# A change to a kernel

A Trainium2 kernel in raw Bass. Each change is traced through the code before it is run; then its result is given, and at the end why.

## The inputs

From the reference program:

~~~python
D_MODEL = 1024
BATCH = 1
SEQ = 256
DEPTH = 1
DEC_BATCH = 8
DEC_SEQ = 8
PAST_LEN = 1024
PAGE_SIZE = 128
HEAD_DIM = 64
NSA_HEADS = D_MODEL // 128
NSA_KV_GROUPS = 2
NSA_REP = NSA_HEADS // NSA_KV_GROUPS
CMP_BLOCK = 32
CMP_STRIDE = 16
CMP_HIDDEN = 2 * HEAD_DIM
SEL_BLOCK = 64
N_SEL = 16
WINDOW = 512
DIFF_HEADS = D_MODEL // 256
DIFF_DV = 2 * HEAD_DIM
ROT_DIM = HEAD_DIM // 4
ROPE_THETA = 500000.0
N_EXPERTS = 32
TOP_K = 4
D_FF = D_MODEL
SWIGLU_LIMIT = 7.0
SWIGLU_ALPHA = 1.702
RMS_EPS = 1e-5
Q_BLOCK = 128
SEL_Q_BLOCK = 32
EXPERT_BLOCK = 128
FORCE_BONUS = 1e4
SCALE = HEAD_DIM ** -0.5
Q_NSA_W = NSA_HEADS * HEAD_DIM
KV_NSA_W = 2 * NSA_KV_GROUPS * HEAD_DIM
GATE_NSA_W = 3 * NSA_HEADS
Q_DIFF_W = DIFF_HEADS * 2 * HEAD_DIM
V_DIFF_W = DIFF_HEADS * DIFF_DV
IN_COLS = Q_NSA_W + 3 * KV_NSA_W + GATE_NSA_W + 2 * Q_DIFF_W + V_DIFF_W + 2 * D_MODEL
kernel_name = 'nsa_diffattn_gated_moe_step'
~~~

The reference program's inputs, by name, type and shape:

~~~text
x_prompt: float32 [1, 256, 1024]
x_sample: float32 [8, 8, 1024]
cache_cmp_kv: float32 [1, 80, 128, 2, 2, 64]
cache_sel_kv: float32 [1, 80, 128, 2, 2, 64]
state_win_kv: float32 [1, 8, 512, 2, 2, 64]
cache_diff_k: float32 [1, 80, 128, 4, 2, 64]
cache_diff_v: float32 [1, 80, 128, 4, 128]
page_table: int32 [8, 8]
norm_mix: float32 [1, 1024]
w_in: float32 [1, 1024, 4888]
cmp_pe: float32 [1, 2, 32, 64]
w_cmp1: float32 [1, 2, 2048, 128]
w_cmp2: float32 [1, 2, 128, 64]
diff_lambda: float32 [1, 4, 64]
diff_subln: float32 [1, 128]
w_br_nsa: float32 [1, 512, 1024]
w_br_diff: float32 [1, 512, 1024]
w_out: float32 [1, 1024, 1024]
norm_ffn: float32 [1, 1024]
w_router: float32 [1, 1024, 32]
b_router: float32 [1, 32]
w_gate_up: float32 [1, 32, 1024, 2048]
b_gate_up: float32 [1, 32, 2048]
w_down: float32 [1, 32, 1024, 1024]
b_down: float32 [1, 32, 1024]
norm_final: float32 [1024]
~~~

## The kernel

This version passes the check below. Parts that the changes do not touch are left out, as marked.

~~~python
import numpy as np
import concourse.bass as bass
from concourse import mybir
from contextlib import ExitStack
F32 = mybir.dt.float32
BF16 = mybir.dt.bfloat16
I32 = mybir.dt.int32
U32 = mybir.dt.uint32
ALU = mybir.AluOpType
ACT = mybir.ActivationFunctionType
AX = mybir.AxisListType.X
SP, POOL = mybir.EngineType.SP, mybir.EngineType.Pool
# ... lines 13 to 19 left out
PAST, PAGE = 1024, 128
NPAGE = PAST // PAGE
NPOOL = (5 * NB * NPAGE + 3) // 4
# ... lines 23 to 81 left out
    d["over"] = np.tile(np.arange(NBLK_OVER), (128, 1))
# ... lines 83 to 96 left out
class Steps:
    def __init__(self, eng, own, primed=()):
        self.eng, self.default, self.base, self.last = eng, own, {}, None
# ... lines 100 to 105 left out
    def own(self):
        sem, n = self.last
        self.eng.wait_ge(sem, self.base.get(sem.name, 0) + n)
    def enter(self, i, per, first=0):
        self.start, self.per = dict(self.n), per
        self.base = {s: i * k - first * k if first else i * k for s, k in per.items()}
# ... lines 112 to 118 left out
def build(nc, io, const_a, at_a, const_b, at_b):
    ctx = ExitStack()
    with ctx:
        sem = lambda name: ctx.enter_context(nc.semaphore(name))
        arena = ctx.enter_context(nc.sbuf_tensor("arena", [128, 53200], F32))
# ... lines 124 to 137 left out
        sel_raw = at(0, 2, NPAGE, 256)
        win_raw = at(4096, 2, WIN // PAGE, 256)
        dv_raw = [[at(6144 + 512 * j, 512) for j in range(NPAGE)],
                  [at(34304 + 512 * j if j < NPAGE - 1 else 30720, 512) for j in range(NPAGE)]]
# ... lines 142 to 155 left out
        dk_raw = at(26624, NPAGE, 512)
# ... lines 157 to 178 left out
        cmp_raw = alloc(NPAGE, 256)
# ... lines 180 to 188 left out
        ptab = alloc(NB * NPAGE)[0:1, :].bitcast(I32)
# ... lines 190 to 199 left out
        def load(eng, name, dst, src, **kw):
# ... lines 201 to 203 left out
            eng.dma_start(dst, src, **kw).then_inc(loaded[name][0], 16)
        def arrived(eng, name):
            eng.wait_ge(loaded[name][0], loaded[name][1])
        stored = sem("stored")
        n_stored = 0
# ... lines 209 to 223 left out
        gate_full, gate_out, gate_stored = sem("gate_full"), sem("gate_out"), [sem(f"gate_stored{k}") for k in range(2)]
        s_full, nmx_ready, e_ready, p_ready = (sem(n) for n in ("s_full", "nmx_ready", "e_ready", "p_ready"))
        pv_full, nsa_out, dif_out = sem("pv_full"), sem("nsa_out"), sem("dif_out")
# ... lines 227 to 234 left out
        STAGES = (("sel", 0), ("win", 0), ("cmp", 0), ("dif", 0), ("dif", 1), ("sel", 1), ("win", 1), ("cmp", 1))
        UNITS = [(kind, t, g) for kind, t in STAGES for g in range(2)]
# ... lines 237 to 240 left out
        def stage_groups(s):
            kind, t = STAGES[s]
# ... lines 243 to 254 left out
        def gates_stored(eng, n):
            eng.wait_ge(gate_stored[n % 2], sum(32 if gate_unit(m)[1] == 2 else 16 for m in range(n % 2, n + 1, 2)))
# ... lines 257 to 261 left out
        G_STAGE = [G_QK + len(qk_groups) + sum(stage_groups(v) for v in range(s)) for s in range(len(STAGES) + 1)]
        G_OUT = G_STAGE[-1]
        G_END = G_OUT + 2
        def out_done(eng, n, sems=tp_out):
            eng.wait_ge(sems[0], n // 2 + 1)
            if n >= 1:
                eng.wait_ge(sems[1], (n + 1) // 2)
        def pe_projection(pe, pairs, first):
            for n, (j0, j1) in enumerate(pairs):
                q = first + n
                for s, j in enumerate((j0, j1)):
# ... lines 273 to 276 left out
                            pe.wait_ge(pj_out[t], 3 * (q - 1) + s + 1)
                        for k in range(KD):
                            last = nc.tensor.matmul(bank(proj_bank(q, 2 * s + t))[:, 0:w], xnT[:, k, 128 * t:128 * t + 128],
                                                    chunk_at(j)[:, k, 0:w], start=(k == 0), stop=(k == KD - 1))
                        last.then_inc(pj_full, 1)
                if n >= 2:
                    for e in range(2):
                        pe.wait_ge(pj_out[e], 3 * (q - 1))
                for k in range(KD):
                    for s, j in enumerate((j0, j1)):
                        w = CHUNKS[j][1]
                        last = nc.tensor.matmul(bank(proj_bank(q, 4))[64 * s:64 * s + 64, 0:w], xnT[:, k, 256:NTOK],
                                                chunk_at(j)[:, k, 0:w], start=(k == 0), stop=(k == KD - 1))
                last.then_inc(pj_full, 1)
        PAIRS_OF_SEQ = NB // 2
        place_in = [sem(f"place_in{k}") for k in range(8)]
        cmp_in, cmp_turned = [sem(f"cmp_half{k}") for k in range(2)], sem("cmp_turned")
        sel_in = place_in[4:8]
        dk_in = [sem(f"dk_in{k}") for k in range(2)]
        win_in = [sem(f"win_in{k}") for k in range(2)]
        dv_in = [sem(f"dv_in{k}") for k in range(4)]
        l_tp, l_out = sem("l_tp"), [sem("l_out_act"), sem("l_out_dve")]
        l_hid, l_gelu = sem("l_hid"), sem("l_gelu")
        l_cur = sem("l_cur")
        l_sc, l_cmp = sem("l_sc"), sem("l_cmp")
        l_nmx, l_exp = sem("l_nmx"), sem("l_exp")
        l_pn, l_grp, l_sum = sem("l_pn"), sem("l_grp"), sem("l_sum")
        l_pv, l_osm = sem("l_pv"), sem("l_osm")
        l_on, l_sq, l_var, l_root, l_odn = (sem(n) for n in ("l_on", "l_sq", "l_var", "l_root", "l_odn"))
        l_act, l_dve = sem("l_act"), sem("l_dve")
        primed = [l_tp, l_out[0], l_out[1], l_sc, l_exp, l_pv]
        def past(eng, s, n):
            eng.wait_ge(s, n + 1)
        KEYW, WINW = NS + PAST, WIN + NS
        e_key, e_win = ebuf[:, 0:KEYW], ebuf[:, KEYW:KEYW + WINW]
        s_key, s_new, s_old = PS[:, 7 * 512 - KEYW:7 * 512], PS[:, 7 * 512 - KEYW:5 * 512], PS[:, 5 * 512:7 * 512]
        s_win = PS[:, 3 * 512:3 * 512 + WINW]
        hidden_at = (bank(2)[:, 0:4 * NCC], bank(3)[:, 0:4 * NCC])
        s_cmp, grouped = bank(2)[:, 256:256 + NCC], bank(2)[:, 320:320 + NCC]
        pv_nsa = bank(2)[:, 0:192].rearrange("p (b d) -> p b d", b=3)
        pv_dif = (bank(2)[:, 192:320], bank(2)[:, 320:448])
        ptl = ptb.rearrange("p (j r) -> p j r", r=128)
        J_WIN, J_NEW, J_NEWD = 8, 12, 15
        T_BANK = (0, 1, 7)
        SCORES, EXPS, VALUES = 3, 4, 3
        SC_D0, SC_D1, SC_NSA = 1, 2, 3
        EXP_DIF, EXP_CMP, EXP_SEL, EXP_WIN = 1, 2, 3, 4
        PV_D0, PV_D1, PV_NSA = 1, 2, 3
        LOOP_GROUPS = ("kd0", "kd1", "kd2", "kd3", "kd4", "kd5", "kd6", "kd7", "kc", "sel0", "sel1", "sel2", "sel3", "win0", "pd0", "win1", "pd1", "pd2", "vc",
                       "nk0", "nk1", "ps0", "ps1", "jo", "pw", "pm", "nk2", "nk3", "nk4", "nk5", "nk6", "nk7", "o")
        LOOP_ENGINE = "ADADADAD" "A" "ADAD" "AADAAD" "ADADDAD" "AADAAAD"
        L_TP = len(LOOP_GROUPS)
        LAST_GROUPS = tuple(g for g in LOOP_GROUPS if g[:2] != "nk")
        FIRST_KEYS = tuple(range(-NPAGE, 0))
        def group_at(name, final=False):
            return (LAST_GROUPS if final else LOOP_GROUPS).index(name)
        def group_engine(n, final=False):
            if n < 0:
                return "AD".index(LOOP_ENGINE[L_TP + n])
            return "AD".index(LOOP_ENGINE[LOOP_GROUPS.index(LAST_GROUPS[n]) if final else n])
        def groups_out(e, i, n, final=False):
            first = sum(group_engine(m) == e for m in FIRST_KEYS)
            turn = sum(group_engine(m) == e for m in range(L_TP))
            if n < 0:
                return i * turn + (first - sum(group_engine(m) == e for m in range(n + 1, 0)))
            return i * turn + (first + sum(group_engine(m, final) == e for m in range(n + 1)))
        def group_out(eng, i, name, final=False):
            n = group_at(name, final)
            e = group_engine(n, final)
            past(eng, l_out[e], groups_out(e, i, n, final))
        def l_out_done(eng, i, n, final=False):
            for e in range(2):
                past(eng, l_out[e], groups_out(e, i, n, final))
        def pages_of(engine, i, b):
            return nc.values_load_multi_w_load_instructions(ptab[0:1, bass.ds(i * (2 * NPAGE) + b * NPAGE, NPAGE)], engines=(engine,),
                                                            min_val=0, max_val=NPOOL - 1)[1]
        def cmp_pages(eng, pages, i, b, these=range(NPAGE), first=False):
            cmp_d = io["cache_cmp_kv"][0].rearrange("n p c g d -> n p (c g d)")
            for pg in these:
                if b or not first:
# ... lines 357 to 362 stand in the diff
            kd_d = io["cache_diff_k"][0].rearrange("n p h c d -> n p (h c d)")
            def sel_pages(i, pages, first=False):
                if not first:
                    past(sp, l_pv, i * VALUES)
                for b in range(2):
                    for k in range(2):
                        for h in range(4):
                            sp.dma_start(sel_raw[:, b, 4 * k + h],
                                         sel_d[bass.ds(pages[b][4 * k + h], 1)].rearrange("a p n -> (a p) n")).then_inc(sel_in[2 * b + k], 16)
            def win_pages(i):
                for b in range(2):
                    sp.dma_start(win_raw[:, b], win_d[bass.ds(2 * i + b, 1)].rearrange("a (s p) n -> p (a s) n", p=128)).then_inc(win_in[b], 16)
            def dk_pages(i, b, pages, first=False):
                for pg, page in enumerate(pages):
                    if first and b:
                        past(sp, l_tp, pg + 1)
                    elif not first:
                        past(sp, l_tp, i * L_TP + (NPAGE - L_TP + group_at(f"nk{pg}" if b else f"kd{pg}") + 1))
                    sp.dma_start(dk_raw[:, pg], kd_d[bass.ds(page, 1)].rearrange("a p n -> (a p) n")).then_inc(dk_in[pg // 4], 16)
            if early:
                out_done(sp, G_QK + 14)
                dk_pages(0, 0, pages_of(SP, 0, 0), True)
                return
            pages = [pages_of(SP, 0, b) for b in range(2)]
            sp.wait_ge(gate_full, 9)
# ... lines 388 to 408 stand in the diff
                for src, dst in ((bd_raw, cur_raw), (bd_rot, cur_rot), (bd_dif, cur_dif)):
                    nc.gpsimd.tensor_copy(dst, src[:, bass.ds(2 * i, 2), :]).then_inc(l_cur, 1)
            arrived(pool, "small")
            out_done(pool, G_QK + 14)
            queries_of(0, True)
            pages = [pages_of(POOL, 0, b) for b in range(2)]
            for n in range(12):
                j, t = gate_unit(n)
                c0 = 2 * D * t + 512 * (j - 6)
                if n == 5:
                    pool.wait_ge(ph_full, 2)
                    cmp_pages(pool, pages[0], 0, 0, first=True)
                if n == 8:
                    cmp_pages(pool, pages[1], 0, 1, first=True)
                pool.wait_ge(gate_out, n + 1)
                if t < 2:
                    pool.dma_start(gate_pre[:, c0:c0 + 512], gate_stage[n % 2]).then_inc(gate_stored[n % 2], 16)
# ... lines 426 to 447 stand in the diff
            pool_moe(pool, st)
        def pe_attention(pe):
            def group_place(i, n, final=False):
                e = group_engine(n - 3, final)
                if not (isinstance(i, int) and i == 0 and n < 3 - NPAGE):
                    past(pe, l_out[e], groups_out(e, i, n - 3, final))
                return bank(T_BANK[(NPAGE + n) % 3])
            def tp(i, name, items, final=False, n=None):
                place = group_place(i, group_at(name, final) if n is None else n, final)
                for src, col in items:
                    r, c = src.shape[0], src.free_size()
                    last = nc.tensor.transpose(place[0:c, col:col + r], src, ident[0:r, 0:r])
                last.then_inc(l_tp, 1)
            def keys(pg):
                return [(dk_raw[:, pg, 128 * h:128 * h + 128], 128 * h) for h in range(4)]
            def cmp_window(c, l):
                q, half = l // 2, l % 2
                both = cmpT.rearrange("p (b m e) r n -> p b m e r n", b=2, m=4)
                return both[:, :, 2 * c:2 * c + 2, half, q % 4, q // 4:q // 4 + NCC].rearrange("p b g n -> p g b n")
            def hidden(c, l):
                last = nc.tensor.matmul(hidden_at[c], w1[:, c, l, :], cmp_window(c, l), start=(l == 0), stop=(l == CB // 2 - 1))
                if l == CB // 2 - 1:
                    last.then_inc(l_hid, 1)
            def turn(i, final):
                def group(name):
                    kind, k = name[:-1], name[-1]
                    if kind == "kd":
                        if int(k) % 4 == 0:
                            pe.wait_ge(dk_in[int(k) // 4], i * 128 + 128)
                        tp(i, name, keys(int(k)), final)
                    elif kind == "nk":
                        if final:
                            return
                        if int(k) % 4 == 0:
                            pe.wait_ge(dk_in[int(k) // 4], i * 128 + 192)
                        tp(i, name, keys(int(k)))
                    elif kind == "sel":
                        b, half = int(k) // 2, int(k) % 2
                        pe.wait_ge(sel_in[int(k)], (i + 1) * 64)
                        tp(i, name, [(sel_raw[:, b, 4 * half + h, 0:128], 128 * h) for h in range(4)], final)
                    elif kind == "win":
                        pe.wait_ge(win_in[int(k)], (i + 1) * 16)
                        tp(i, name, [(win_raw[:, int(k), h, 0:128], 128 * h) for h in range(4)], final)
                    elif kind in ("pd", "ps") and k != "2":
                        past(pe, l_exp, i * EXPS + (EXP_DIF if kind == "pd" else EXP_SEL))
                        tp(i, name, [(e_key[:, NS + 512 * int(k) + 128 * j:NS + 512 * int(k) + 128 * j + 128], 128 * j) for j in range(4)], final)
                    elif name == "pd2":
                        tp(i, name, [(ebuf[:, 0:128], 0)], final)
                    elif name == "pw":
                        past(pe, l_exp, i * EXPS + EXP_WIN)
                        tp(i, name, [(e_win[:, 128 * j:128 * j + 128], 128 * j) for j in range(4)], final)
                    elif name == "pm":
                        tp(i, name, [(ebuf[:, 0:128], 0), (e_win[:, WIN:WINW], 128), (pn, 256)], final)
                    else:
                        assert name == "o"
                        pe.wait_ge(l_odn, i + 1)
                        pe.wait_ge(l_osm, i + 1)
                        tp(i, name, [(osm, 0), (odn, 128)], final)
                def dif_scores(b):
                    for k0 in (0, 512):
                        for h in range(4):
                            last = nc.tensor.matmul(s_old[32 * h:32 * h + 32, k0:k0 + 512], cur_dif[:, b, 32 * h:32 * h + 32], kdT[:, h, k0:k0 + 512],
                                                    start=(b == 0), stop=(b == 1))
                    if b == 1:
                        for b2 in range(2):
                            for h in range(4):
                                last = nc.tensor.matmul(s_new[32 * h:32 * h + 32], cur_dif[:, b2, 32 * h:32 * h + 32], kdnT[:, h, SEQ:NTOK],
                                                        start=(b2 == 0), stop=(b2 == 1))
                    last.then_inc(l_sc, 1)
                def dif_values(b):
                    for k in range(2):
                        pe.wait_ge(dv_in[2 * b + k], i * 64 + 64)
                    for j in range(NPAGE + 1):
                        for h in range(4):
                            out = pv_dif[b][32 * h:32 * h + 32]
                            if j < NPAGE:
                                nc.tensor.matmul(out, ptl[:, j, 32 * h:32 * h + 32], dv_raw[b][j][:, 128 * h:128 * h + 128], start=(j == 0), stop=False)
                            else:
                                last = nc.tensor.matmul(out, ptl[0:NS, J_NEWD, 32 * h:32 * h + 32], proj[0:NS, 2, P_VD + 128 * h:P_VD + 128 * h + 128], start=False, stop=True)
                    last.then_inc(l_pv, 1)
                def nsa_values():
                    for br, n, j0 in ((2, WIN // PAGE, J_WIN), (1, NPAGE, 0), (0, 0, 0)):
# ... lines 530 to 545 left out
                    last.then_inc(l_pv, 1)
# ... lines 547 to 612 left out
                for pg in range(2, 6):
                    group(f"nk{pg}")
# ... lines 615 to 626 left out
            past(pe, l_pv, 0)
            for n in FIRST_KEYS:
                if n % 4 == 0:
                    pe.wait_ge(dk_in[(NPAGE + n) // 4], 64)
                tp(0, None, keys(NPAGE + n), n=n)
# ... lines 632 to 637 left out
        def l_evac(eng, st, i, name, copy, final=False, n=None):
            n = group_at(name, final) if n is None else n
            past(eng, l_tp, i * L_TP + (NPAGE + n + 1))
            done = l_out[group_engine(n, final)]
            src = bank(T_BANK[(NPAGE + n) % 3])
            s4 = src.rearrange("p (k n) -> p k n", k=4)
            if n < 0 or name[:2] in ("kd", "nk"):
                pg = NPAGE + n if n < 0 else int(name[2])
                st(copy(kdT[:, :, 128 * pg:128 * pg + 128], s4), done)
# ... lines 647 to 665 left out
            else:
                assert name == "o"
                for g in range(2):
                    d = onT[64 * g:64 * g + 64, :, bass.ds(i * 16 + SEQ, 2 * NT)].rearrange("p r (b t) -> p r b t", b=2)
# ... lines 670 to 673 left out
                d = odT[:, :, bass.ds(i * 16 + SEQ, 2 * NT)]
# ... lines 675 to 680 left out
        def first_pages(dve, st):
            dve.wait_ge(gate_full, 3)
            for pg in range(NPAGE):
                if pg % 4 == 0:
                    dve.wait_ge(cmp_in[pg // 4], 64)
                out = cmpT[:, 0:8, :, 8 * pg:8 * pg + 8].rearrange("p m r n -> p m n r")
                st(nc.vector.transpose(out, cmp_raw[:, pg].rearrange("p (m d) -> p m d", d=32)), cmp_turned)
        def act_attention(act, st):
            copy = lambda d, s: nc.scalar.activation(d, s, ACT.Copy)
            gates_stored(act, 10)
# ... lines 691 to 737 left out
        def dve_attention(dve, st):
            V = nc.vector
            before, st = st, Steps(dve, l_dve, primed)
            gates_stored(dve, 10)
            def turn_pages(i, b, cs=(0, 1), pages=range(NPAGE)):
                for pg in pages:
                    if pg % 4 == 0:
                        dve.wait_ge(cmp_in[pg // 4], i * 128 + 64 * b + 64)
                    m0, m1 = 4 * cs[0], 4 * cs[-1] + 4
                    out = cmpT[:, 8 * b + m0:8 * b + m1, :, 8 * pg:8 * pg + 8].rearrange("p m r n -> p m n r")
                    st(V.transpose(out, cmp_raw[:, pg, 32 * m0:32 * m1].rearrange("p (m d) -> p m d", d=32)), cmp_turned if 1 in cs else None)
            def turn(i, final):
# ... lines 750 to 762 left out
                newd = const("newd", NB // 2, NS)[:, bass.ds(i, 1), :].rearrange("p a n -> p (a n)")
# ... lines 764 to 799 left out
                newn = const("newn", NB // 2, NS)[:, bass.ds(i, 1), :].rearrange("p a n -> p (a n)")
# ... lines 801 to 813 left out
                past(dve, l_pv, i * VALUES + PV_D1)
# ... lines 815 to 819 left out
                gi = gS[:, bass.ds(i, 1), :].rearrange("p a b -> p (a b)")
# ... lines 821 to 829 left out
                if not final:
                    turn_pages(i + 1, 1, pages=range(4))
# ... lines 832 to 836 left out
                past(dve, l_pv, i * VALUES + PV_NSA)
# ... lines 838 to 845 left out
                if not final:
                    turn_pages(i + 1, 1, pages=range(4, NPAGE))
# ... lines 848 to 949 left out
        def m_out_done(eng, n):
            eng.wait_ge(m_out[0], n // 2 + 1)
            if n >= 1:
                eng.wait_ge(m_out[1], (n + 1) // 2)
# ... lines 954 to 957 left out
        def gate_up_weights(eng, e, c):
            eng.dma_start(gu_w[:, 2 * c:2 * c + 2, :], expert_rows(wgu[e, :, 2 * c:2 * c + 2, :], e)).then_inc(gu_in[c], 16)
        def down_weights(eng, e, u, h):
            eng.dma_start(down_w[u][h], expert_rows(wdn[e, :, h, :, :], e)).then_inc(down_in[u][h], 16)
        def sync_merge(sp):
            w_nsa = io["w_br_nsa"][0].rearrange("(g r d) n -> g d r n", g=2, r=4)
            w_dif = io["w_br_diff"][0].rearrange("(k p) n -> p k n", p=128)
            for c in range(2):
# ... lines 966 to 970 left out
                if c == 0:
                    for n in (10, 11):
                        gates_stored(sp, n)
                    past(sp, l_tp, NPAGE + (PAIRS_OF_SEQ - 1) * L_TP + group_at("kd7", True) + 1)
# ... lines 975 to 977 left out
            past(sp, l_pv, PAIRS_OF_SEQ * VALUES + (PV_D1 - VALUES))
            load(sp, "gates1", gsig[0:ROWS[1], 1], gate_pre[0:ROWS[1], 2 * D:4 * D])
            past(sp, l_pv, PAIRS_OF_SEQ * VALUES)
            load(sp, "wout", w_out, io["w_out"][0].rearrange("(k p) n -> p k n", p=128))
            past(sp, l_tp, NPAGE + (PAIRS_OF_SEQ - 1) * L_TP + len(LAST_GROUPS))
# ... lines 983 to 1006 left out
            def pair_weights(i, first, late, second):
                for c in range(4):
                    sp.wait_ge(e_used, i * 12 + (c - 7))
                    gate_up_weights(sp, first, c)
# ... lines 1011 to 1016 left out
                for h in range(2):
                    sp.wait_ge(e_used, i * 12 + (h - 3))
                    down_weights(sp, first, 0, h)
# ... lines 1020 to 1028 left out
            def pair_weights_as_freed(i, first, second):
                for c in range(4):
                    sp.wait_ge(e_used, i * 12 + (c - 7))
                    gate_up_weights(sp, first, c)
                for h in range(2):
                    sp.wait_ge(e_used, i * 12 + (h - 3))
                    down_weights(sp, first, 0, h)
# ... lines 1036 to 1043 left out
            with sp.Fori(2, FREED_PAIRS) as i:
                pair_weights_as_freed(i, bass.ds(2 * i, 1), bass.ds(2 * i + 1, 1))
                second_down(i, bass.ds(2 * i + 1, 1))
            pair_weights_as_freed(FREED_PAIRS, 2 * FREED_PAIRS, 2 * FREED_PAIRS + 1)
            with sp.Fori(FREED_PAIRS + 1, NE // 2) as i:
                pair_weights(i, bass.ds(2 * i, 1), bass.ds(2 * i - 1, 1), bass.ds(2 * i + 1, 1))
            sp.wait_ge(blocks_ready, 1)
            more = sp.value_load(novi[0:1, 0:1], min_val=0, max_val=NBLK_OVER // 2)
            expert_of = lambda at: bass.ds(sp.value_load(ebi[0:1, bass.ds(at, 1)], min_val=0, max_val=NE - 1), 1)
# ... lines 1053 to 1061 left out
            for k, t in enumerate(LAST_TILES):
# ... lines 1063 to 1065 left out
        def pool_moe(pool, st):
# ... lines 1067 to 1076 left out
            with pool.Fori(0, more + NE // 2) as i:
                for u in range(2):
                    past(pool, yb_full, i * 2 + (u + 1))
                    bias_rows(u, ohb[0:96, bass.ds(2 * i + (u + 2), 1)])
# ... lines 1081 to 1185 left out
                nc.tensor.matmul(bank(7)[:, 0:NE], nb[0:NE], dispatch_const("before")[0:NE], start=True, stop=True)
# ... lines 1187 to 1300 left out
        def act_merge(act, st):
            A = nc.scalar.activation
            for v, (t, nh) in enumerate(V3):
# ... lines 1304 to 1316 left out
            for j, t in enumerate(T_ORDER):
# ... lines 1318 to 1403 left out
        def dve_merge(dve, st):
# ... lines 1405 to 1589 left out
            op(V.tensor_tensor, etmp, nr.unsqueeze(1).to_broadcast([128, NBLK_OVER, NE]), dispatch_const("over").unsqueeze(2).to_broadcast([128, NBLK_OVER, NE]), ALU.is_le)
# ... lines 1591 to 1612 left out
            def spread_gates(st, i):
                st(V.tensor_copy(cur_tg, slot_tg[:, bass.ds(i, 1), :].rearrange("p a c -> p (a c)")))
# ... lines 1615 to 1700 left out
        def _(sp):
            def store(dst, src):
                nonlocal n_stored
                n_stored += 16
                sp.dma_start(dst, src).then_inc(stored, 16)
# ... lines 1706 to 1772 left out
        def _(pool):
# ... lines 1774 to 1778 left out
            for k, s in enumerate(primed):
# ... lines 1780 to 1782 left out
        def _(pe):
# ... lines 1784 to 1790 left out
            for k, t in enumerate(TILE_ORDER):
# ... lines 1792 to 1822 left out
            for n, (t, what) in enumerate(qk_groups):
# ... lines 1824 to 1829 left out
                if what == "kc":
                    cols = [P_SEL, P_WIN] + ([P_CMP, P_CMP + 128] if t < 2 else [])
                    tp(G_QK + n, [(proj[0:r, t, c:c + 128], r * k) for k, c in enumerate(cols)])
# ... lines 1833 to 1842 left out
            def scores(s):
                kind, t = STAGES[s]
# ... lines 1845 to 1861 left out
            def probs_t(s):
                kind, t = STAGES[s]
# ... lines 1864 to 1876 left out
            def values(s):
                kind, t = STAGES[s]
# ... lines 1879 to 1897 left out
                last.then_inc(pv_full, 1)
# ... lines 1899 to 1906 left out
            n = len(STAGES)
# ... lines 1908 to 1933 left out
        def projection_out(eng, st, q, which, copy):
            for s in range(2):
                j = PAIRS[q][s]
                eng.wait_ge(pj_full, 5 * (q % 3) + 2 * s + which + 1)
                place(copy, st, j, which, bank(proj_bank(q, 2 * s + which)), 128, which)
            eng.wait_ge(pj_full, 5 * (q % 3) + 5)
# ... lines 1940 to 1952 left out
        def qk_out(st, n, which, copy):
# ... lines 1954 to 1979 left out
            for k, (d, s) in enumerate(parts):
                st(copy(d, s), tp_out[which] if k == len(parts) - 1 else None)
        def prompt_evac(eng, st, s, which, copy):
            if s >= 1:
                eng.wait_ge(pv_full, s)
            rows = min(128, unit_keys(2 * s))
            for j in range(stage_groups(s)):
                n = G_STAGE[s] + j
                if n % 2 == which:
                    eng.wait_ge(tp_full, n + 1)
# ... lines 1990 to 1996 left out
        def _(act):
# ... lines 1998 to 2006 left out
            for k, t in enumerate(TILE_ORDER):
# ... lines 2008 to 2032 left out
            def gate_copy(n):
                t, dst = gate_unit(n)[1], gate_stage[n % 2]
                act.wait_ge(gate_full, n + 1)
                if n >= 2:
                    gates_stored(act, n - 2)
# ... lines 2038 to 2069 left out
            n = len(STAGES)
            for s in range(n + 1):
# ... lines 2072 to 2098 left out
                if s - 1 in NSA_LAST:
                    t = NSA_LAST.index(s - 1)
                    act.wait_ge(pv_full, s)
# ... lines 2102 to 2104 left out
        def _(dve):
# ... lines 2106 to 2112 left out
            for k, t in enumerate(TILE_ORDER):
# ... lines 2114 to 2119 left out
            for k, t in enumerate(TILE_ORDER):
# ... lines 2121 to 2222 left out
            n = len(STAGES)
            for s in range(n + 1):
# ... lines 2225 to 2236 left out
                if s - 1 in DIF:
                    t = DIF.index(s - 1)
                    dve.wait_ge(pv_full, s)
# ... lines 2240 to 2248 left out
_INS = ['x_prompt', 'x_sample', 'cache_cmp_kv', 'cache_sel_kv', 'state_win_kv', 'cache_diff_k', 'cache_diff_v',
# ... lines 2250 to 2265 left out
    arrays, io = {}, {}
# ... lines 2267 to 2269 left out
        io[name] = nc.dram_tensor("in_" + name, a.shape, _mybir.dt.from_np(a.dtype), kind="ExternalInput").ap()
    for name, a in (("const_a", const_a), ("const_b", const_b)):
        arrays["in_" + name] = a
        io[name] = nc.dram_tensor("in_" + name, a.shape, _mybir.dt.from_np(a.dtype), kind="ExternalInput").ap()
    for name, shape in _OUTS:
        io[name] = nc.dram_tensor("out_" + name, shape, F32, kind="ExternalOutput").ap()
# ... lines 2276 to 2278 left out
~~~

## The check

Each version is built for the chip and then run in the instruction-level simulator with its race detector on. The run must end, and the outputs must be finite and agree with the reference within bounds. A version can fail by a data race, a semaphore race, a deadlock, NaN or inf, wrong values, a read of memory that it has not written, or a refusal by the build. The simulator fills memory that was never written with NaN and refuses most reads of bytes that still belong to an earlier tile.

## Change 1, to the kernel above

~~~diff
--- before.py
+++ after.py
@@ -357,6 +357,12 @@
                     eng.wait_ge(cmp_turned, i * 16 + (8 * b - 7 + pg) if not first else pg + 1)
                 eng.dma_start(cmp_raw[:, pg],
                               cmp_d[bass.ds(pages[pg], 1)].rearrange("a (k r) n -> (a r) k n", r=4)).then_inc(cmp_in[pg // 4], 16)
+        vd_d = io["cache_diff_v"][0].rearrange("n p h e -> n p (h e)")
+        def value_pages(eng, pages, i, b, first=False):
+            for pg, page in enumerate(pages):
+                if pg == 0 and not first:
+                    past(eng, l_pv, i * VALUES + ((PV_D1 if b else PV_D0) - VALUES))
+                eng.dma_start(dv_raw[b][pg], vd_d[bass.ds(page, 1)].rearrange("a p n -> (a p) n")).then_inc(dv_in[2 * b + pg // 4], 16)
         def sync_attention(sp, early):
             flat = lambda name: io[name][0].rearrange("n p c g d -> n p (c g d)")
             sel_d, win_d = flat("cache_sel_kv"), flat("state_win_kv")
@@ -388,21 +394,23 @@
             sel_pages(0, pages, True)
             sp.wait_ge(gate_full, 12)
             win_pages(0)
+            sp.wait_ge(pv_full, len(STAGES))
+            value_pages(sp, pages[0], 0, 0, True)
             dk_pages(0, 1, pages[1], True)
+            for n in (10, 11):
+                gates_stored(sp, n)
+            sp.wait_ge(stored, n_stored)
+            value_pages(sp, pages[1], 0, 1, True)
             with sp.Fori(1, PAIRS_OF_SEQ) as i:
                 pages = [pages_of(SP, i, b) for b in range(2)]
                 dk_pages(i, 0, pages[0])
+                value_pages(sp, pages[0], i, 0)
                 dk_pages(i, 1, pages[1])
                 sel_pages(i, pages)
                 win_pages(i)
+                value_pages(sp, pages[1], i, 1)
             sync_merge(sp)
         def pool_attention(pool, st):
-            vd_d = io["cache_diff_v"][0].rearrange("n p h e -> n p (h e)")
-            def values_in(pages, i, b, first=False):
-                for pg, page in enumerate(pages):
-                    if pg == 0 and not first:
-                        past(pool, l_pv, i * VALUES + ((PV_D1 if b else PV_D0) - VALUES))
-                    pool.dma_start(dv_raw[b][pg], vd_d[bass.ds(page, 1)].rearrange("a p n -> (a p) n")).then_inc(dv_in[2 * b + pg // 4], 16)
             def queries_of(i, first=False):
                 if not first:
                     past(pool, l_sc, i * SCORES)
@@ -426,22 +434,17 @@
                 else:
                     for h in range(2):
                         pool.dma_start(gate_pre[0:NS, c0 + 256 * h:c0 + 256 * h + 256], gate_stage[n % 2][64 * h:64 * h + 64, 0:256]).then_inc(gate_stored[n % 2], 16)
-            pool.wait_ge(pv_full, len(STAGES))
-            values_in(pages[0], 0, 0, True)
             for n in (10, 11):
                 gates_stored(pool, n)
             pool.wait_ge(stored, n_stored)
             cmp_pages(pool, pages_of(POOL, 1, 0), 1, 0)
-            values_in(pages[1], 0, 1, True)
             def next_turn(i, last):
-                pages = [pages_of(POOL, i, b) for b in range(2)]
-                cmp_pages(pool, pages[1], i, 1, range(4))
+                pages = pages_of(POOL, i, 1)
+                cmp_pages(pool, pages, i, 1, range(4))
                 queries_of(i)
-                cmp_pages(pool, pages[1], i, 1, range(4, NPAGE))
-                values_in(pages[0], i, 0)
+                cmp_pages(pool, pages, i, 1, range(4, NPAGE))
                 if not last:
                     cmp_pages(pool, pages_of(POOL, i + 1, 0), i + 1, 0)
-                values_in(pages[1], i, 1)
             with pool.Fori(1, PAIRS_OF_SEQ - 1) as i:
                 next_turn(i, False)
             next_turn(PAIRS_OF_SEQ - 1, True)
~~~

### Trace

1. Hunks in order.
   - Hunk 1 adds `vd_d` and `value_pages(eng, pages, i, b, first)` at build scope. It writes `dv_raw[b][pg]`, waits on `l_pv` and increments `dv_in[2 * b + pg // 4]`.
   - Hunk 2 makes SP call it. Turn 0 b=0 comes after `pv_full` 8, and turn 0 b=1 after `gates_stored` 10, 11 and `stored`. In the loop, b=0 sits between the two `dk_pages` calls and b=1 after `win_pages`. `values_in` goes from Pool.
   - Hunk 3 removes Pool's `pv_full` wait and its value calls. For its own turn, `next_turn` now reads only the page list of b=1.

2. Names and shapes. `value_pages` uses `l_pv`, `VALUES`, `PV_D0`, `PV_D1`, `past`, `dv_raw` and `dv_in`, all set earlier in `build`. The source is one page of `[128, 512]` float32 and the destination is `at(..., 512)` in the F32 arena, so nothing is cast. The Trainium skill's DMA page ties casts and accumulates to GpSimd and lets SP issue plain copies, so the move to SP is legal. On Pool, `pages = pages_of(POOL, i, 1)` is a flat list and `cmp_pages` indexes it as `pages[pg]`. SP already loaded both page lists and kept them to `sel_pages`, so its count of sixteen page values stays, only live for longer.

3. Counts on `dv_in`. One call gives four DMAs to each of two semaphores, 4*16 = 64. PE waits `i * 64 + 64`: 64 at turn 0, 128 at turn 1, 512 at turn 7. Could turn i's increments fill turn i-1's wait? For b=0 the issue waits on `past(l_pv, 3i + (1-3))`, meaning l_pv ≥ 3i-1. With the priming increment that is D0 of turn i-1 finished: at i=1, ≥ 2, the prime plus one. PE passed its `dv_in` wait before those matmuls. For b=1 it is ≥ 3i, the prime plus two at i=1, hence D1 of turn 0 done. Both the counts and the overwrite of `dv_raw` are closed by `last.then_inc(l_pv, 1)`.

4. Does SP's in-order stream make a cycle? Iteration i=1: `dk_pages(1,0)` waits for kd0..kd7 of turn 0, which need `dk_in` 128, issued by `dk_pages(0,1)` before the loop. Then `value_pages(1,0)` waits for D0 of turn 0. D0 needs `dv_in` 64 for b=0, already issued, plus scores. The nk groups PE may meet on the way need `dk_in` 192, given by `dk_pages(1,0)`, which stands ahead of the new wait. `dk_pages(1,1)` then waits for nk groups of turn 0, `sel_pages` for l_pv ≥ 4, all of turn 0, and `value_pages(1,1)` for l_pv ≥ 3, already met.

5. Middle trip i=4: D0, D1 and NSA of turn 3 need values, sel and win pages all issued in iteration 3, and nk groups of turn 3 need `dk_pages(4,0)`, the first item of iteration 4. At i=7 the same holds with the nk groups of turn 6; turn 7 is final and `nk` returns early. No wait on SP needs a DMA standing behind it.

6. Start-up order. SP waits `pv_full` 8 before `dk_pages(0,1)`, which formerly came first. Does any prompt stage need those keys? PE transposes `FIRST_KEYS` from b=0 pages (`dk_in` 64), which were issued by the early call. The b=1 pages are first read by kd0. PE's eight prompt stages are the eight `pv_full` increments, and they ask nothing of SP that is printed. `win_pages(0)` and `sel_pages(0)` remain ahead of the new wait.

7. SP's `gates_stored` 10, 11: the increments come from Pool DMAs after `gate_out` 11 and 12, and Pool needs `ph_full`, `cmp_turned` and `gate_out` there, nothing from this point of SP. `stored`: `n_stored` grows while SP's body is traced. Could its value at this call be smaller than Pool's? Every such store is issued by SP. Pool waits for its total before `cmp_pages(1, 0)`, whose data the attention turns need. A counted store placed after SP's attention and merge would therefore block the passing kernel, so the counts agree provided the body at 1706 to 1772 follows that shape.

8. Removed ordering for the first b=1 load. The old call followed `cmp_pages(..., 1, 0)`, whose waits reach cmp_turned 16-7+7 = 16, so it also followed DVE's turning of both halves. Is prompt work of DVE or ACT at words 34304..37887 and 30720..31231 now unordered with the DMA? SP's preceding `dk_pages(0,1,first)` waits at pg 7 on `past(l_tp, 8)`, all eight first-key transposes. Group -2 waits for evacuation of -5 and group -1 for -4. The last eight letters of `LOOP_ENGINE` are D A A D A A A D for n = -8..-1, so DVE's -5 and ACT's -4 were evacuated. Both engines have thus entered attention, past their prompt work in queue order. ACT's gate stage reads are closed by `gates_stored`.

9. The first b=0 load goes to words 6144..10239. The old path had the same `pv_full` 8, plus Pool's earlier `gate_out` 12, `ph_full` 2 and `out_done`. SP has `gate_full` 12, and its early branch has `out_done(sp, G_QK + 14)`. Could ACT's gate copies touch those words? They read PSUM and write `gate_stage`, whose address is omitted; even Pool did not wait for the last gate stores before this load, so `gate_stage` likely does not lie there in a passing kernel.

10. Pool after removal. The lost waits are `pv_full` 8 and the `l_pv` pair. Its remaining writes are `cmp_raw`, guarded by `cmp_turned`, and the `cur_*` copies, guarded by `past(l_sc, 3i)`, which is all scores of turn i-1. `cmp_pages(1,0)` without `pv_full` writes `cmp_raw`, already in use since gate 5. `pool_moe` starts slightly less ordered; its opening lines are left out, and its printed loop waits on `yb_full`.

11. Merge. `sync_merge` loads follow on SP with explicit `l_tp` and `l_pv` waits, up to 3*8-1 and 24. The last value DMA was issued earlier, and PE's `dv_in` 512 wait precedes the D0 and D1 increments, so an overwrite behind those waits is ordered.

12. Weighing. No printed line yields a cycle, a miscount or an unordered access. The riskiest new access is the turn 0 b=1 load without the `cmp_turned` 16 ordering, closed by `past(sp, l_tp, pg + 1)` in `dk_pages` together with `gates_stored` and `stored`. A residue remains in the hidden address layout and the start of `pool_moe`. The forecast is that it will pass.

Verdict before the run: it passes the check (chance of passing: 84 in 100).

### Result

The version passed the check. It also gave the right result on a Trainium2 chip.

## Why change 1 passed

A near version failed with a data race:

~~~text
RaceCondition: Single-core race (core 0)
WRITE(arena) without proper synchronization with prior op READ(arena) that updates gate_stored1 to 112, but this WRITE only waited on gate_stored1 >= 96. Both are SDMA packets (numbered per (queue, engine) ring, over the whole run, in the order their producers registered them): prior is packets on SWDGE queue 0 (qPoolDynamic) engines 0,1,2,3,4,5,6,7,8,9,10,11,12,13,14,15 (#30 on engine 0); current is packets on HWDGE queue of SP (qSPDynamicHW) engines 0,1,2,3,4,5,6,7,8,9,10,11,12,13,14,15 (#183 on engine 0): different DMA queues, and nothing but a waited semaphore orders packets across queues. [cut]
[cut]
~~~

From that version to this one:

~~~diff
--- before.py
+++ after.py
@@ -398,4 +398,6 @@
             value_pages(sp, pages[0], 0, 0, True)
             dk_pages(0, 1, pages[1], True)
+            for n in (10, 11):
+                gates_stored(sp, n)
             sp.wait_ge(stored, n_stored)
             value_pages(sp, pages[1], 0, 1, True)
~~~

The easiest place to break is the first `value_pages(sp, pages[1], 0, 1, True)`. Pool's DMAs still read `gate_stage[n % 2]` after ACT filled it, and the new writer sits on another queue. Pool used to wait `gates_stored(pool, n)` for 10 and 11 itself; SP now has its own copy of that loop.

The near version differs only in that loop. Its message gives a Pool DMA read that brings `gate_stored1` to 112 and an SP write ordered only to 96. If one of the odd units 1 to 9 has t = 2, these five sum to 4*16 + 32 = 96, and the next DMA, of unit 11, brings 112. A unit with t = 2 is stored by two DMAs of 16 each, so 112 is the full count or the first half of unit 11; `gate_unit` is left out and does not settle which. The 96 is likely `gates_stored(act, n - 2)` at n = 11, reached through other waits. `gates_stored(act, 10)` concerns the even semaphore, so nothing covered unit 11's store. The write is likely a `dv_raw[1]` page over `gate_stage[1]`; the addresses of `gate_stage` are not printed.

The rule comes from the message and the Trainium skill's DMA page: a waited completion semaphore orders DMAs across queues, and the queues alone do not. Waiting with `gates_stored(sp, 11)` for the full count of unit 11, at least 112, supplies it. The values moved cleanly because `l_pv` guards reuse and each call still gives 64 per `dv_in`.

The trace in hindsight. The forecast was right. Steps 8 and 12 decided it by naming `gates_stored`, though step 7 weighed that wait only for deadlock.

Step 8, "ACT's gate stage reads": ACT writes the stage; Pool's DMAs read it. Steps 3, 5 and 11 take eight turns. `bass.ds(i * 16 + SEQ, 2 * NT)` and the 64-row NS halves give NT 8, NB 8, four pairs. So "512 at turn 7" is 256 at turn 3, "turn 7 is final" is turn 3, and "3*8-1 and 24" is 11 and 12, waited as 12 and 13.

Step 7's store count, step 9's address inference and step 10's `pool_moe` rested on left-out lines. The pass settles these doubts for the simulator, and the stated chip run gave the right result.

To carry over. When a DMA load moves from one issuing engine to another, list every semaphore wait that stood before it on the old engine, and check that each wait guarding the destination's earlier DMA readers, the last store of each parity included, now stands before it on the new one.
